# A change to a kernel

A Trainium2 kernel in raw Bass. Each change is traced through the code before it is run; then its result is given, and at the end why.

## The inputs

From the reference program:

~~~python
D_MODEL = 1024
BATCH = 1
SEQ = 512
DEPTH = 2
N_META = 16
MLA_HEADS = 8
Q_LORA = 384
KV_LORA = 256
QK_NOPE = 64
QK_ROPE = 32
V_HEAD = 64
ROPE_THETA = 10000.0
Q_BLOCK = 128
HG_HEADS = 4
HG_KDIM = 128
HG_VDIM = 128
HG_CHUNK = 64
D_FF = 2816
EPS = 1e-6
NEG_BIG = -1e30
F_MIN = 1e-20
MLA_WIDTH = MLA_HEADS * V_HEAD
HG_FWIDTH = HG_HEADS * HG_KDIM
HG_WIDTH = HG_HEADS * HG_VDIM
IN_SPLITS = (Q_LORA, KV_LORA, QK_ROPE, HG_FWIDTH, HG_FWIDTH, HG_WIDTH, HG_WIDTH, D_MODEL, D_MODEL)
D_IN = sum(IN_SPLITS)
DEPTH_2 = 1
SSM_WIDTH = D_MODEL // 2
SSM_GROUP = 16
SSM_GROUPS = SSM_WIDTH // SSM_GROUP
SSM_STATE = 64
N_HEADS = 8
HEAD_DIM = 64
ATTN_WIDTH = N_HEADS * HEAD_DIM
KV_DIM = HEAD_DIM
IDX_HEADS = 4
IDX_DIM = 64
INDEX_TOPK = 256
N_BRANCH = 2
D_FF_2 = -(-8 * D_MODEL // (3 * 256)) * 256
RMS_EPS = 1e-6
DT_MIN = 1e-3
DT_MAX = 1e-1
IN_SIZES = (SSM_WIDTH, ATTN_WIDTH, KV_DIM, KV_DIM, IDX_HEADS * IDX_DIM, IDX_DIM, IDX_HEADS, N_BRANCH * D_MODEL)
def setup_inputs(seed=0):
    out = dict(first_inputs(seed))
    for name, value in second_inputs(seed + 1).items():
        if name != "x":
            out[name + "_2"] = value
    return out
def setup_inputs(seed=0):
    import zlib
    import numpy as np
    out = dict(_drawn_inputs(seed))
    spreads = {}
    factors = {'ffn1_norm': 3.308,
     'mix_norm': 3.058,
     'q_norm': 8.0,
     'kv_norm': 8.0,
     'hg_lb_raw': 2.827,
     'hg_norm': 4.759,
     'ffn2_norm': 3.972,
     'norm1_g_2': 4.723,
     'A_re_2': 64.0,
     'A_im_2': 36.392,
     'log_dt_2': 36.976,
     'B_re_2': 51.296,
     'B_im_2': 51.168,
     'C_re_2': 51.352,
     'C_im_2': 51.816,
     'b_glu_2': 44.317,
     'q_norm_g_2': 8.0,
     'k_norm_g_2': 8.0,
     'idx_k_norm_g_2': 7.672,
     'norm2_g_2': 3.569}
    for name, (base, spread) in spreads.items():
        noise = np.random.default_rng([zlib.crc32(name.encode()), seed]).standard_normal(out[name].shape)
        drawn = base * np.exp(spread * noise) if base else spread * noise
        out[name] = __import__('jax').numpy.asarray(drawn.astype(out[name].dtype))
    for name, factor in factors.items():
        out[name] = (out[name] * factor).astype(out[name].dtype)
    return out
~~~

## The kernel

This version passes the check below. Parts that the changes do not touch are left out, as marked.

~~~python
from contextlib import ExitStack
import numpy as np
import concourse.bass as bass
from concourse import mybir
F32 = mybir.dt.float32
F32R = mybir.dt.float32r
I32 = mybir.dt.int32
ALU = mybir.AluOpType
ACT = mybir.ActivationFunctionType
AX = mybir.AxisListType.X
P = 128
D = 1024
KD = D // P
N_META, SEQ = 16, 512
T1 = N_META + SEQ
DEPTH = 2
EPS = 1e-6
HEADS = 8
# ... lines 19 to 22 left out
HG = 4
DFF = 2816
FT = DFF // P
SEGS = (8, 8, 6)
GRP, STATE, PCH = 32, 64, 16
CH = 8
NCH = SEQ // CH
# ... lines 30 to 36 left out
U_UKV = U_UQ + 6
U_HG = U_UKV + 8
# ... lines 39 to 57 left out
SPL, PAIRS = 4, 2
AHEAD = 3
TT1 = [(0, 16)] + [(16 + 128 * i, 128) for i in range(4)]
TT2 = [(128 * i, 128) for i in range(4)]
C_ID, C_CAUSAL, C_ROT, C_SWAP, C_BD, C_ONES = (128 * i for i in range(6))
# ... lines 63 to 67 left out
C_PH = C_KIDX + CH + 1
C_EPS = C_PH + 6
NCONST = C_EPS + 4
V_GAIN = 0
# ... lines 72 to 81 left out
    def __init__(self, eng, sem):
        self.eng, self.sem, self.base, self.count = eng, sem, 0, 0
# ... lines 84 to 87 left out
def build(nc, a, out):
    with ExitStack() as ctx:
# ... lines 90 to 97 left out
        xh = at("xh", [P, KD, T1], F32R)
        xl = at("xl", [P, KD, T1], F32R)
# ... lines 100 to 109 left out
        HF = at("HF", [P, HG, T1], F32, oa + 8 * T1 * 4)
# ... lines 111 to 113 left out
        rstd = at("rstd", [P, T1])
# ... lines 115 to 135 left out
        R = at("R", [P, 13120])
# ... lines 137 to 140 left out
        ident, causal, rotm, swap, bd64, ones = (cc(o) for o in (C_ID, C_CAUSAL, C_ROT, C_SWAP, C_BD, C_ONES))
        eps = con[:, C_EPS:C_EPS + 4]
        mask_i = con[:, C_MASK:C_MASK + 1024].bitcast(I32).rearrange("p (l t) -> p l t", l=8)
        pair = [ctx.enter_context(nc.psum_tensor(f"pair{i}", [P, 2, 512], F32)) for i in range(PAIRS)]
        aux45 = ctx.enter_context(nc.psum_tensor("aux45", [P, 2, 512], F32))
        aux67 = ctx.enter_context(nc.psum_tensor("aux67", [P, 2, 512], F32))
        bank = [aux45[:, 0, :], aux45[:, 1, :], aux67[:, 0, :], aux67[:, 1, :]]
# ... lines 148 to 150 left out
        S = {n: ctx.enter_context(nc.semaphore(n)) for n in ("apart s5v_in gate_sig gates_in split_hi split_done gemm_done evacuated norm_act x_ready ss_done rms_done rstd_ok "
                  "silu_done a_done ahi_done a_ready sig_done m_done mhi_done m_ready consts_in params_in "
                  "dve_step act_step cur_ok rot_done rope_ready rope_copied vt_done vt_copied "
                  "hg_act s5_pre kd_ready lv_done merged_lv kq_ready kht_done kht_copied ds_done s_ready o_done o_evac "
                  "hgsq hgss hgrms yb_in ybhi yo_ready oth "
                  "u_perm u_out u_in s5_par tab_ok wt_done wt_copied mk_done mk_copied toep_in x_done z_ok zs_done st_ok "
# ... lines 157 to 163 left out
        def U(l, k, i=0):
            return (B2 + k if l is None else l * LAYER + k) + i * 4
        def apart(eng):
            eng.sem_inc(S["apart"], 1)
        def halves(ap, th):
            return ap.rearrange("p (a t) -> p a t", a=2)
        def psum_pair(k, th):
            return pair[k % PAIRS][:, :, 0:th]
# ... lines 172 to 175 left out
        ROPED = (SQ, SQA, A32)
        HSQ, HRMS = (SQ, SQA), (GS, SG)
# ... lines 178 to 183 left out
        vtok = R[:, 8448:11008].rearrange("p (c v) -> p c v", c=5)
        oT = R[:, 11008:13120].rearrange("p (j t) -> p j t", j=4)
# ... lines 186 to 208 left out
        WW = [W, spare[:, 0:1024].rearrange("p (g k c) -> p g k c", g=8, k=CH)]
        EE = [E, R[:, 5120:6272].rearrange("p (g k c) -> p g k c", g=8, k=CH + 1)]
        bt = spare[:, 1024:2080]
        WT = R[:, 9344:10368].rearrange("p (g r) -> p g r", g=8)
        TO = R[:, 10368:11392].rearrange("p (g r) -> p g r", g=8)
        MK = R[0:PCH, 11392:12416].rearrange("p (g r) -> p g r", g=8)
# ... lines 215 to 224 left out
        relb = [ybuf, z_out]
        negq = [negr[:, 64 * i * (i + 1):64 * (i + 1) * (i + 2)] for i in range(4)]
        negm = [negt[:, 64 * i * (i + 1):64 * (i + 1) * (i + 2)] for i in range(4)]
# ... lines 228 to 260 stand in the diff
                return 0, 0, None
            return st - c0, st + sz - c0, causalr[:, :] if sz == P else causal[0:sz, 0:sz]
        def mask2(i, c0, c1):
# ... lines 264 to 266 left out
        def _(sp):
            def load(l, k, src, kt, i=0):
                sp.wait_ge(S["gemm_done"], U(l, k, i) + 1)
                apart(sp)
                sp.dma_start(raw[:, k % SPL, 0:kt * P].rearrange("p (k m) -> p k m", k=kt), src).then_inc(raw_loaded[k % SPL], 16)
            def cols(w, l, k0, kt, c0):
                if l is None:
                    v = w[k0 * P:(k0 + kt) * P, :].rearrange("(k p) m -> p k m", p=P)
# ... lines 275 to 321 left out
        def _(pool):
            pool.sem_inc(S["gemm_done"], SPL)
            pool.sem_inc(S["evacuated"], PAIRS)
# ... lines 325 to 354 left out
            def tables(b):
                for tab, na, nb, xr, xi, kn in ((WW[b % 2], 0, 1, Dr, Di, CH), (EE[b % 2], 2, 3, Cr, Ci, CH + 1)):
                    for g0, n in ((0, 8),) if kn == CH else ((0, 4), (4, 4)):
                        sh = [P, n, kn, PCH]
                        gs = slice(8 * b + g0, 8 * b + g0 + n)
                        part, t = tab[:, g0:g0 + n], bt[:, 0:n * kn * PCH].rearrange("p (g k c) -> p g k c", g=n, k=kn)
# ... lines 361 to 364 left out
                        add = nc.gpsimd.tensor_tensor(part, part, t, ALU.add)
# ... lines 366 to 380 left out
            for _ in first:
                pass
            for b in range(4):
# ... lines 384 to 389 left out
                for _ in tables(b + 1) if b < 3 else ():
                    pass
            run(None, U_GLU, [4] * 4, 1)
            run(None, U_PROJ2, [4] * 4, 4)
            run(None, U_WO2, [KD] * 4, 2)
# ... lines 395 to 406 stand in the diff
                        norm_sum(*sums)
                    for n, (w, x) in enumerate(((wh, xs[0]), (wh, xs[1]), (wl, xs[0]))):
                        for h in range(2):
# ... lines 410 to 416 stand in the diff
                for h in range(2):
                    mm = nc.tensor.matmul(pa[:, h, 0:T // 2], ones, tm(SQA)[:, h * (T // 2):(h + 1) * (T // 2)],
                                          start=True, stop=True)
                mm.then_inc(S["ss_done"], 1)
            def ffn(l, ub, fi, x0, T, nrm):
                th = T // 2
                k, f0 = ub, 0
                for g, nf in enumerate(SEGS):
                    peel = 0
                    if g == 0:
                        peel = 1
                        for j in range(4):
                            gemm(l, k + j, KD, (xh, xl), th,
                                 ready=(lambda kk: (S["x_ready"], x0 + kk + 1)) if j == 0 else None,
                                 sums=(nrm, T) if j == 0 else None)
                    with pe.Fori(0, nf // 2 - peel) as i:
                        for j in range(4):
                            gemm(l, k + 4 * peel + j, KD, (xh, xl), th, i)
                    k += 2 * nf
                    with pe.Fori(0, KD // 4) as i:
                        for j in range(4):
                            gemm(l, k + j, nf, (ah, al), th, i,
                                 ready=(lambda kk, f0=f0: (S["a_ready"], fi * FT + f0 + kk + 1)) if j == 0 else None)
                    k += KD
                    f0 += nf
            def proj(l, ub, y, th, yr):
                with pe.Fori(0, KD // 4) as i:
                    for j in range(4):
                        gemm(l, ub + j, 4, y, th, i, ready=(lambda kk: (S["yo_ready"], yr + kk + 1)) if j == 0 else None)
            def wo(l, ub, th, m0):
                with pe.Fori(0, KD // 4) as i:
# ... lines 448 to 454 stand in the diff
                    i, h = divmod(n, HEADS)
# ... lines 456 to 467 stand in the diff
                        if msk is not None:
                            mm = nc.tensor.matmul(b[0:sz, m0:m1], identr[:, :] if sz == P else ident[0:sz, 0:sz], msk, start=False, stop=True)
                    mm.then_inc(sm["s_done"], 1)
# ... lines 471 to 477 stand in the diff
                    i, h = divmod(n, HEADS)
# ... lines 479 to 498 stand in the diff
                        ks, kn = tt[x]
                        mm = nc.tensor.matmul(bank[3][0:sz, h * 64:h * 64 + 64], ptbuf[n % 2][0:kn, x, 0:sz], v_of(x, kn, h),
                                              start=(x == 0), stop=(x == i))
                    mm.then_inc(sm["pv_done"], 1)
                def turn_out(i):
                    st, sz = tt[i]
                    pe.wait_ge(sm["osb_ok"], base * len(tt) + i + 1)
                    round_free()
                    for j in range(4):
                        mm = nc.tensor.transpose(bank[2][:, j * 128:j * 128 + sz], osb[0:sz, j * 128:(j + 1) * 128], ident[0:sz, 0:sz])
                    mm.then_inc(sm["pt_done"], 1)
                scores(0)
                for n in range(A.n):
                    if n + 1 < A.n:
                        scores(n + 1)
# ... lines 514 to 519 stand in the diff
                        turn_out((n - 2) // HEADS)
                values(A.n - 1)
                turn_out(len(tt) - 1)
            def v_turns(src, base):
                for i, (st, sz) in enumerate(TT1):
                    r = base + i
                    if i >= 2:
                        pe.wait_ge(S["vt_copied"], r - 1)
                    for j in range(4):
                        mm = nc.tensor.transpose(bank[2 + i % 2][0:sz, j * 128:(j + 1) * 128], src(j, st, sz), ident)
                    mm.then_inc(S["vt_done"], 1)
            with pe.Fori(0, DEPTH) as l:
# ... lines 532 to 534 left out
                for j in range(KQ + KKV):
                    gemm(l, U_C + j, KD, (xh, xl), th, ready=(lambda kk: (S["x_ready"], xb + kk + 1)) if j == 0 else None,
                         sums=(xb + KD, T1) if j == 0 else None)
# ... lines 538 to 543 left out
                def rotate(u, pa=aux45, src=SG):
                    pe.wait_ge(S["evacuated"], U(l, u) + 1 + PAIRS)
                    for h in range(2):
                        mm = nc.tensor.matmul(pa[:, h, 0:th], rotm, tm(src)[:, h * th:(h + 1) * th], start=True, stop=True)
                    mm.then_inc(S["rot_done"], 1)
                rotate(U_C + 5)
                gemm(l, U_UQ + 4, KQ, (ah, al), th)
                gemm(l, U_UQ + 5, KQ, (ah, al), th)
                for j in range(8):
                    if j == 1:
                        rotate(U_UQ + 4, aux45, GS)
                    if j == 2:
                        rotate(U_UQ + 5, aux67)
                    gemm(l, U_UKV + j, KKV, (ah[:, KQ:KQ + KKV, :], al[:, KQ:KQ + KKV, :]), th,
# ... lines 558 to 572 stand in the diff
                    nl = sz.bit_length()
                    for m in range(nl):
                        if m or i == 0:
# ... lines 576 to 578 left out
                        for h in range(HG):
# ... lines 580 to 583 left out
                            mm = nc.tensor.matmul(bank[lv % 2][0:sz, h * 128:h * 128 + n], lt, rt, start=True, stop=True)
                        mm.then_inc(S["lv_done"], 1)
# ... lines 586 to 594 left out
                    for h in range(HG):
                        mm = nc.tensor.transpose(bank[3][0:sz, h * 128:(h + 1) * 128], kh[:, h, 0:sz], ident)
                    mm.then_inc(S["kht_done"], 1)
                    pe.wait_ge(S["merged_lv"], l * LEVELS + lv)
                    for h in range(HG):
                        mm = nc.tensor.matmul(bank[2][:, h * 128:h * 128 + sz], vtok2[0:sz, i, h * 128:(h + 1) * 128],
                                              attnT[0:sz, h, 0:sz], start=True, stop=(i == 0))
                        if i > 0:
                            mm = nc.tensor.matmul(bank[2][:, h * 128:h * 128 + sz], Sst[:, h, :], qt[:, h, 0:sz],
                                                  start=False, stop=True)
                    mm.then_inc(S["o_done"], 1)
                    pe.wait_ge(S["kht_copied"], l * 5 + i + 1)
                    for h in range(HG):
                        mm = nc.tensor.matmul(bank[3][:, h * 128:(h + 1) * 128], khT[0:sz, h, :],
                                              vtok2[0:sz, i, h * 128:(h + 1) * 128], start=True, stop=True)
                    mm.then_inc(S["ds_done"], 1)
                def hg_sum(h):
# ... lines 612 to 614 left out
                    for x in range(2):
                        mm = nc.tensor.matmul((aux45, aux67)[h % 2][:, x, 0:th], ones, tm(HSQ[h % 2])[:, x * th:(x + 1) * th],
# ... lines 617 to 621 left out
                for h in range(HG):
                    for x in range(2):
                        gemm(l, U_PROJ + 2 * h + x, 4, (ah[:, 0:4, :], al[:, 0:4, :]), th,
                             ready=(lambda kk: (S["yo_ready"], l * 8 + kk + 1)) if h == x == 0 else None)
# ... lines 626 to 723 left out
        def _(act):
# ... lines 725 to 732 left out
            def ahead(l, k, i=0, turns=1):
                kts = KT2 if l is None else KT1 + KT1[:AHEAD]
                if k + AHEAD < len(kts):
                    first = 0 if turns > 1 else 4 * i if isinstance(i, int) else 0
                    n = {kts[k + AHEAD + first + 4 * t] for t in range(turns)}
                    assert len(n) == 1
                    hi(l, k + AHEAD, i, P * n.pop())
# ... lines 740 to 775 left out
            def residual(l, ub, nrm, gain, T):
                for m in range(KD):
                    act.wait_ge(S["evacuated"], U(l, ub + m) + 1 + PAIRS)
# ... lines 779 to 781 left out
            def store(l, ub, nrm, gain, T):
                for m in range(KD):
                    ahead(l, ub + m)
                    act.wait_ge(S["evacuated"], U(l, ub + m) + 1 + PAIRS)
                    act.dma_start(out[m * P:(m + 1) * P, :], hT[:, m, N_META:T1]).then_inc(S["stored"], 16)
            def gate(l, ub, g, T, sets):
                act.wait_ge(S["evacuated"], U(l, ub + g) + 1 + PAIRS)
                nc.scalar.activation(gst[:, g % 2, 0:T], gst[:, g % 2, 0:T], ACT.Sigmoid).then_inc(S["gate_sig"], 1)
                act.wait_ge(S["gate_sig"], sets * (2 * KD) + g + 1)
                act.dma_start(gscr[g, :, 0:T], gst[:, g % 2, 0:T]).then_inc(gate_stored[g % 2], 16)
                ahead(l, ub + g)
            def gates_back(l, ub, T, dst, sets):
                for x in range(2):
                    act.wait_ge(gate_stored[x], sets * (KD * 16) + KD * 16)
                act.wait_ge(S["gemm_done"], U(l, ub + 2 * KD) + SPL)
                act.dma_start(dst, gscr[:, :, 0:T].rearrange("m p t -> p m t")).then_inc(S["gates_in"], 16)
            def merged(l, ub, T, m0):
                for m in range(KD):
                    act.wait_ge(S["m_done"], m0 + m + 1)
                    nc.scalar.activation(mh[:, m, 0:T], tm(MB[m % 2], T), ACT.Copy).then_inc(S["mhi_done"], 1)
                    ahead(l, ub + m)
            def v_copies(dst, base):
                for i, (st, sz) in enumerate(TT1):
                    act.wait_ge(S["vt_done"], base + i + 1)
                    nc.scalar.activation(dst[0:sz, i, :], bank[2 + i % 2][0:sz, :], ACT.Copy).then_inc(S["vt_copied"], 1)
            def attention(A, base, between=None):
                tt, sm = A.tt, A.sem
                for n in range(A.n):
                    i, h = divmod(n, HEADS)
                    st, sz = tt[i]
# ... lines 812 to 822 stand in the diff
                        between(n)
            act.wait_ge(S["params_in"], 16)
            for m in range(KD):
# ... lines 826 to 828 left out
                prep(hT[:, m, :], vec[:, V_GAIN + m:V_GAIN + m + 1], xh[:, m, :], T1, SQ2[m % 2])
# ... lines 830 to 836 left out
            with act.Fori(0, DEPTH) as l:
# ... lines 838 to 840 left out
                for j in range(KQ + KKV):
                    act.wait_ge(S["evacuated"], U(l, U_C + j) + 1 + PAIRS)
                    prep(ckr[:, j, :], pcur[:, j:j + 1], ah[:, j, :], T1)
                    ahead(l, U_C + j)
                rms(nb + 1, T1, QLORA, rstd_q, aux45, 1, QK ** -0.5)
                rms(nb + 2, T1, KVLORA, rstd_kv, aux67)
                for j in range(1 + 6 + 8):
                    ahead(l, U_C + 5 + j)
                    if j == 6:
                        act.wait_ge(S["rope_ready"], 3 * l + 1)
                        nc.scalar.activation(kT[64:96, :, :], tm(ROPED[0])[64:96, :].unsqueeze(1).broadcast_to([ROPE, HEADS, T1]),
                                             ACT.Copy).then_inc(S["rope_copied"], 1)
                    if j in (9, 10):
                        act.wait_ge(S["rope_ready"], 3 * l + j - 7)
                        for x in range(4):
                            ins = nc.scalar.activation(qT[64:96, 4 * (j - 9) + x, :], tm(ROPED[j - 8])[32 * x:32 * x + 32, :], ACT.Copy)
# ... lines 857 to 864 stand in the diff
                            for j in range(4):
                                nc.scalar.activation(x[:, j, :], x[:, j, :], ACT.Silu).then_inc(S["hg_act"], 1)
                    if n == HG_SIG:
                        act.wait_ge(S["evacuated"], U(l, U_HG + 12) + PAIRS)
                        for j in range(4):
                            nc.scalar.activation(HK[:, j, :], HF[:, j, :], ACT.Sigmoid, scale=-1.0)
                            nc.scalar.activation(HF[:, j, :], HF[:, j, :], ACT.Sigmoid).then_inc(S["hg_act"], 1)
                attention(at1, l, hg_inputs)
                v_copies(vtok2, l * 10 + 5)
                lv = g = 0
                for i, (st, sz) in enumerate(TT1):
# ... lines 876 to 886 left out
                    nc.scalar.activation(HQ[:, :, st:st + sz], bank[2].rearrange("p (h t) -> p h t", h=HG)[:, :, 0:sz],
                                         ACT.Copy, scale=128 ** -0.5).then_inc(S["o_evac"], 1)
                def hg_square(h):
                    nc.scalar.activation(tm(HSQ[h % 2]), HQ[:, h, :], ACT.Square).then_inc(S["hgsq"], 1)
                def hg_rms(h):
                    act.wait_ge(S["hgss"], l * HG + h + 1)
                    nc.scalar.activation(halves(tm(HRMS[h % 2]), T1), (aux45, aux67)[h % 2][:, :, 0:T1 // 2], ACT.Sqrt,
                                         scale=1.0 / 128, bias=eps[:, 0:1]).then_inc(S["hgrms"], 1)
# ... lines 895 to 898 left out
                for j in range(4):
                    nc.scalar.activation(ah[:, j, :], oT[:, j, :], ACT.Copy).then_inc(S["oth"], 1)
# ... lines 901 to 916 left out
            for m in range(KD):
                if m >= 2:
                    act.wait_ge(S["x_ready"], X2 + m - 1)
                nc.scalar.activation(tm(SQ2[m % 2], SEQ), hT[:, m, N_META:T1], ACT.Square,
                                     scale=vec[:, V_GAIN + 48 + m:V_GAIN + 49 + m]).then_inc(S["norm_act"], 1)
# ... lines 922 to 978 left out
            def rows_of_chunk(b):
                act.wait_ge(S["wt_done"], b + 1)
                for x in range(2):
                    ins = nc.scalar.activation(WT[:, 4 * x:4 * x + 4, :], bank[x].rearrange("p (g r) -> p g r", g=4), ACT.Copy)
# ... lines 983 to 988 left out
            for b in range(4):
                act.wait_ge(S["s5_pre"], 4 + b)
                nc.scalar.activation(tmp[:, 0:512], tmp[:, 0:512], ACT.Sin, scale=-1.0, bias=con[:, C_PH + 5:C_PH + 6])
                nc.scalar.activation(tmp[:, 512:1024], tmp[:, 512:1024], ACT.Sin,
                                     scale=con[:, C_PH + 4:C_PH + 5]).then_inc(S["act_step"], 1)
# ... lines 994 to 1008 left out
            def s5_out(n):
                if n < 4:
                    y_out(3, 2 * n, 2 * n + 2)
                if n == 4:
                    for x in range(2):
                        act.wait_ge(gate_stored[x], (DEPTH * KD + KD) * 16)
                    act.wait_ge(S["gemm_done"], U(None, U_GLU) + SPL)
# ... lines 1016 to 1027 left out
                if 0 <= j < 4:
                    act.wait_ge(S["evacuated"], U(None, U_GLU + j) + 1 + PAIRS)
                    nc.scalar.activation(glu[j % 3], glu[j % 3], ACT.Sigmoid, bias=vec[:, V_BG + j:V_BG + j + 1]).then_inc(S["gl_sig"], 1)
                    ahead(None, U_GLU + j)
                j = n - GLU_AT - 4
                if 0 <= j < 4:
                    act.wait_ge(S["gl_in"], 4 + j + 1)
                    nc.scalar.activation(ah[:, 4 + j, 0:SEQ], glu[j % 3], ACT.Copy).then_inc(S["gl_hi"], 1)
# ... lines 1036 to 1042 stand in the diff
            residual(None, U_WO2, n2 + 1, lambda m: vec[:, V_GAIN + 64 + m:V_GAIN + 65 + m], SEQ)
            ffn(None, U_F3, 2 * DEPTH, SEQ, None, None, store)
            act.wait_ge(S["stored"], 16 * KD)
        @block.vector
# ... lines 1047 to 1055 stand in the diff
                    v.tensor_copy(tm(SQA, T), tm(sq, T))
                else:
                    v.tensor_tensor(tm(SQA, T), tm(SQA, T), tm(sq, T), ALU.add)
                return v.scalar_tensor_tensor(lo, src, gain, hi.bitcast(F32), ALU.mult, ALU.subtract).then_inc(S["x_ready"], 1)
            def inv_rms(n, T, dst):
                dve.wait_ge(S["rms_done"], n + 1)
                v.reciprocal(dst[:, 0:T], dst[:, 0:T]).then_inc(S["rstd_ok"], 1)
                dve.wait_ge(S["rstd_ok"], n + 1)
            def add_residual(l, k, m, factor, T, i=0):
                dve.wait_ge(S["gemm_done"], U(l, k, i) + 1 + SPL)
                hm = hT[:, m, T1 - T:T1] if isinstance(m, int) else hT[:, bass.ds(m, 1), T1 - T:T1].rearrange("p o t -> p (o t)")
                v.scalar_tensor_tensor(halves(hm, T // 2), psum_pair(k, T // 2), factor, halves(hm, T // 2),
                                       ALU.mult, ALU.add).then_inc(S["evacuated"], 1)
# ... lines 1069 to 1073 left out
            def ffn(l, ub, fi, T, factor, last):
                k, f0, th = ub, 0, T // 2
                apart(dve)
                for g, nf in enumerate(SEGS):
                    with dve.Fori(0, nf // 2) as i:
                        for j in range(2):
# ... lines 1080 to 1083 left out
                            dve.wait_ge(S["evacuated"], U(l, k + 2 * j + 1, i) + 1 + PAIRS)
# ... lines 1085 to 1098 left out
            def gate(l, ub, g, T, sets, scale):
                if g >= 2:
                    dve.wait_ge(gate_stored[g % 2], sets * (KD * 16) + g // 2 * 16)
                evac(l, ub + g, gst[:, g % 2, 0:T], scale, T // 2)
            def gated(l, k, m, gates, T):
                evac(l, k, gates[:, m, :], gates[:, m, :], T // 2)
            def merged(l, ub, gates, T, m0):
# ... lines 1106 to 1108 left out
                for m in range(KD):
# ... lines 1110 to 1112 left out
                    evac(l, ub + m, buf, gates[:, KD + m, :], T // 2)
                    dve.wait_ge(S["evacuated"], U(l, ub + m) + 1 + PAIRS)
                    v.tensor_tensor(buf, buf, gates[:, m, :], ALU.add).then_inc(S["m_done"], 1)
# ... lines 1116 to 1151 stand in the diff
                    step(v.reciprocal(rinv[0:sz, i % 2, :], rsum[0:sz, i % 2, :]))
                    v.tensor_tensor(osb[0:sz, :].rearrange("p (h d) -> p h d", h=HEADS),
                                    bank[3][0:sz, :].rearrange("p (h d) -> p h d", h=HEADS),
                                    rinv[0:sz, i % 2, :].unsqueeze(2).broadcast_to([sz, HEADS, 64]), ALU.mult).then_inc(sm["osb_ok"], 1)
                def copy_out(i):
                    st, sz = tt[i]
                    ctr["r"] += 1
                    dve.wait_ge(sm["pt_done"], rbase + ctr["r"])
                    v.tensor_copy(out_to[:, :, st:st + sz], bank[2].rearrange("p (j t) -> p j t", j=4)[:, :, 0:sz]).then_inc(sm["pt_copied"], 1)
                    dve.wait_ge(sm["pt_copied"], rbase + ctr["r"])
                row_max(0)
# ... lines 1163 to 1168 stand in the diff
                    if n >= 1 and (n - 1) % HEADS == HEADS - 1:
                        normalise((n - 1) // HEADS)
                    if n >= 2 and (n - 2) % HEADS == HEADS - 1:
                        copy_out((n - 2) // HEADS)
                normalise(len(tt) - 1)
                copy_out(len(tt) - 1)
            dve.wait_ge(S["params_in"], 16)
            for m in range(KD):
                if m >= 1:
                    dve.wait_ge(S["x_ready"], m)
                prep(m, hT[:, m, :], vec[:, V_GAIN + m:V_GAIN + m + 1], xh[:, m, :], xl[:, m, :], T1, m == 0, SQ2[m % 2])
# ... lines 1180 to 1202 left out
            with dve.Fori(0, DEPTH) as l:
# ... lines 1204 to 1227 left out
                for j in range(4):
                    dve.wait_ge(S["gemm_done"], U(l, U_UQ + j) + 1 + SPL)
                    v.tensor_tensor(halves(qT[0:64, 2 * j, :], th), psum_pair(U_UQ + j, th)[0:64], halves(rstd_q[0:64, :], th), ALU.mult)
                    v.tensor_tensor(halves(qT[0:64, 2 * j + 1, :], th), psum_pair(U_UQ + j, th)[64:128], halves(rstd_q[64:128, :], th),
                                    ALU.mult).then_inc(S["evacuated"], 1)
                rope(0)
                evac(l, U_UQ + 4, tm(GS), rstd_q, th)
                evac(l, U_UQ + 5, tm(SG), rstd_q, th)
                for j in range(4):
                    dve.wait_ge(S["gemm_done"], U(l, U_UKV + j) + 1 + SPL)
                    v.tensor_tensor(halves(kT[0:64, 2 * j, :], th), psum_pair(U_UKV + j, th)[0:64], halves(rstd_kv[0:64, :], th), ALU.mult)
                    v.tensor_tensor(halves(kT[0:64, 2 * j + 1, :], th), psum_pair(U_UKV + j, th)[64:128], halves(rstd_kv[64:128, :], th),
                                    ALU.mult).then_inc(S["evacuated"], 1)
                    if j == 0:
                        rope(1, aux45, GS)
                    if j == 1:
                        rope(2, aux67)
                dve.wait_ge(S["rope_copied"], 3 * l + 3)
                apart(dve)
# ... lines 1247 to 1262 stand in the diff
                lv = 0
                for i, (st, sz) in enumerate(TT1):
                    nl = sz.bit_length()
                    def blk(x, m, st=st, sz=sz):
                        return x[:, :, st:st + sz].rearrange("p h (b m) -> p h b m", m=m)
                    def merge(m, n, sz=sz):
# ... lines 1269 to 1272 left out
                        dst = attnT[0:sz, :, 0:sz]
                        msk = mask_i[0:sz, m:m + 1, 0:sz]
                        src = bank[n % 2][0:sz, :].rearrange("p (h t) -> p h t", h=HG)
                        if m == 0:
                            v.copy_predicated(dst, msk.broadcast_to([sz, HG, sz]), src[:, :, 0:sz]).then_inc(S["merged_lv"], 1)
                        else:
                            hm = 1 << (m - 1)
                            nb_ = sz // (2 * hm)
                            v.copy_predicated(dst.rearrange("p h (b m) -> p h b m", m=2 * hm)[:, :, :, hm:],
                                              msk.rearrange("p o (b m) -> p o b m", m=2 * hm)[:, :, :, hm:].broadcast_to([sz, HG, nb_, hm]),
                                              src[:, :, 0:sz // 2].rearrange("p h (b m) -> p h b m", m=hm)).then_inc(S["merged_lv"], 1)
# ... lines 1284 to 1317 left out
                    else:
                        for h in range(HG):
                            ins = v.scalar_tensor_tensor(Sst[:, h, :], Sst[:, h, :], HF[:, h, st + sz - 1:st + sz], ds[:, h, :], ALU.mult, ALU.add)
# ... lines 1321 to 1546 left out
                    v.tensor_copy(halves(glu[j % 3], th), psum_pair(U_GLU + j, th)).then_inc(S["evacuated"], 1)
# ... lines 1548 to 1566 left out
GAINS = ("ffn1_norm", "mix_norm", "ffn2_norm")
# ... lines 1568 to 1615 left out
    parts = [cols(n[k][l]) for l in range(DEPTH) for k in GAINS] + [cols(n["final_norm"]), cols(n["norm1_g_2"][0]), cols(n["norm2_g_2"][0])]
# ... lines 1617 to 1639 left out
~~~

## The check

Each version is built for the chip and then run in the instruction-level simulator with its race detector on. The run must end, and the outputs must be finite and agree with the reference within bounds. A version can fail by a data race, a semaphore race, a deadlock, NaN or inf, wrong values, a read of memory that it has not written, or a refusal by the build. The simulator fills memory that was never written with NaN and refuses most reads of bytes that still belong to an earlier tile.

## Change 1, to the kernel above

~~~diff
--- before.py
+++ after.py
@@ -228,33 +228,42 @@
         gates1 = gat[:, :].rearrange("p (m t) -> p m t", t=T1)
         gates2 = gat[:, 0:2 * KD * SEQ].rearrange("p (m t) -> p m t", t=SEQ)
         hgv = [gst[:, 0, :], gst[:, 1, :], negt[:, 0:T1], negt[:, T1:2 * T1]]
-        HG_SILU, HG_SIG, HG_F = 23, 33, 35
+        HG_SILU, HG_SIG, HG_F = 23, 32, 34
+        HG_WHOLE = (0, 24, 33)
         EARLY = 8
         SKIP_AT, GLU_AT, PROJ_AT = 9, 15, 23
-        def hg_units(n):
-            return range(n * 16 // at1.n, (n + 1) * 16 // at1.n)
+        def hg_slices(n):
+            if n >= 39:
+                return 0, 0
+            x = ((1, 2), (1, 2), (1, 1))[n % 3]
+            return (KD, x[0] + x[1]) if n in HG_WHOLE else x
+        def hg_done(n, slot):
+            before = sum(sum(hg_slices(x)) for x in range(n))
+            return (before + sum(hg_slices(n)[:slot + 1])) // KD
+        def hg_ends(n, slot):
+            return range(hg_done(n, 0) if slot else hg_done(n - 1, 1) if n else 0, hg_done(n, slot))
         pbuf = [tmp[:, i * T1:(i + 1) * T1] for i in range(2)]
         ptbuf = [tmp[:, 2 * T1 + i * 640:2 * T1 + (i + 1) * 640].rearrange("p (c t) -> p c t", c=5) for i in range(2)]
         osb = tmp[:, 2336:2848]
         class Attn:
-            def __init__(self, tt, name):
+            def __init__(self, tt, name, sets):
                 self.tt, self.n = tt, len(tt) * HEADS
+                self.sets = sets
                 self.sem = {}
                 for s in "s_done max_done p_done pt_done pt_copied pv_done osb_ok".split():
                     self.sem[s] = ctx.enter_context(nc.semaphore(f"{name}_{s}"))
-                self.rounds = []
-                self.last = {}
+                self.chunks = []
                 for step in range(self.n):
                     i = step // HEADS
-                    ch = [c for c in range(i + 1) if tt[c][1] == 128]
-                    small = [c for c in range(i + 1) if tt[c][1] < 128]
-                    rr = [ch + small] if len(ch + small) <= 4 else [ch, small]
-                    for r in rr:
-                        self.rounds.append((step, r))
-                    self.last[step] = len(self.rounds)
-        at1, at2 = Attn(TT1, "mla"), Attn(TT2, "dsa")
+                    self.chunks.append([c for c in range(i + 1) if tt[c][1] == 128] + [c for c in range(i + 1) if tt[c][1] < 128])
+            def score(self, n):
+                return self.sets[n % 2]
+            def turned(self, n, x, rows, sz):
+                return bank[2][0:rows, x * 128:x * 128 + sz] if x < 4 else self.score(n)[0:rows, 1, 384:384 + sz]
+        at1 = Attn(TT1, "mla", (aux45, pair[1]))
+        at2 = Attn(TT2, "dsa", (aux45[:, 0:1, :], aux45[:, 1:2, :]))
         def rounds_until(A, n):
-            return A.last[n] + sum(1 for i in range(len(A.tt)) if HEADS * i + HEADS + 1 < n)
+            return n + 1 + sum(1 for i in range(len(A.tt)) if HEADS * i + HEADS + 1 < n)
         def mask1(i, c0, c1):
             st, sz = TT1[i]
             if c1 <= st:
@@ -395,12 +404,14 @@
             ffn(None, U_F3)
         @block.tensor
         def _(pe):
-            def gemm(l, k, kt, xs, th, i=0, ready=None, t0=0, sums=None):
-                pe.wait_ge(S["split_done"], U(l, k, i) + 1)
-                pe.wait_ge(S["evacuated"], U(l, k, i) + 1)
+            def gemm(l, k, kt, xs, th, i=0, ready=None, t0=0, sums=None, part=None, alone=False):
+                part = range(kt) if part is None else part
+                if part[0] == 0:
+                    pe.wait_ge(S["split_done"], U(l, k, i) + 1)
+                    pe.wait_ge(S["evacuated"], U(l, k, i) + (PAIRS if alone else 1))
                 s = k % SPL
-                pp = pair[k % PAIRS]
-                for kk in range(kt):
+                pp = pair[0 if alone else k % PAIRS]
+                for kk in part:
                     if ready is not None:
                         pe.wait_ge(*ready(kk))
                     if sums is not None and kk == kt - 1:
@@ -410,7 +421,8 @@
                             mm = nc.tensor.matmul(pp[:, h, 0:th], w[:, s, kk * P:(kk + 1) * P],
                                                   x[:, kk, t0 + h * th:t0 + (h + 1) * th],
                                                   start=(kk == 0 and n == 0), stop=(kk == kt - 1 and n == 2))
-                mm.then_inc(S["gemm_done"], 1)
+                if part[-1] == kt - 1:
+                    mm.then_inc(S["gemm_done"], 1)
             def norm_sum(t, T, pa=aux45):
                 pe.wait_ge(S["consts_in"], 16)
                 pe.wait_ge(S["x_ready"], t)
@@ -448,7 +460,7 @@
                     for j in range(4):
                         gemm(l, ub + j, KD, (mh, ml), th, i,
                              ready=(lambda kk: (S["m_ready"], m0 + kk + 1)) if j == 0 else None)
-            def attention(A, base, lhs_q, rhs_k, v_of, mask_of, between=None):
+            def attention(A, base, lhs_q, rhs_k, v_of, mask_of, between=None, after=None):
                 tt, sm = A.tt, A.sem
                 ctr = {"r": 0}
                 def scores(n):
@@ -456,12 +468,14 @@
                     st, sz = tt[i]
                     K = st + sz
                     wide = K > 512
-                    back = 1 if wide or (n >= 1 and tt[(n - 1) // HEADS][0] + 128 > 512) else 2
-                    if n >= back:
-                        pe.wait_ge(sm["p_done"], base * A.n + n - back + 1)
+                    if n >= 2:
+                        pe.wait_ge(sm["p_done"], base * A.n + n - 1)
+                        if len(A.chunks[n - 2]) > 4:
+                            pe.wait_ge(sm["pt_copied"], base * (A.n + len(tt)) + rounds_until(A, n - 2))
                     if h == 0 and A is at2:
                         pe.wait_ge(S["negm_ok"], i + 1)
-                    parts = [(bank[n % 2], 0, K)] if not wide else [(bank[0], 0, K // 2), (bank[1], K // 2, K)]
+                    to = A.score(n)
+                    parts = [(to[:, 0, :], 0, K)] if not wide else [(to[:, 0, :], 0, K // 2), (to[:, 1, :], K // 2, K)]
                     for b, c0, c1 in parts:
                         mm = nc.tensor.matmul(b[0:sz, 0:c1 - c0], lhs_q(h, st, sz), rhs_k(h, c0, c1), start=True, stop=mask_of(i, c0, c1)[2] is None)
                         m0, m1, msk = mask_of(i, c0, c1)
@@ -471,7 +485,7 @@
                 def round_free():
                     r = ctr["r"]
                     if r:
-                        pe.wait_ge(sm["pt_copied"], base * (len(A.rounds) + len(tt)) + r)
+                        pe.wait_ge(sm["pt_copied"], base * (A.n + len(tt)) + r)
                         apart(pe)
                     ctr["r"] += 1
                 def turn(n):
@@ -479,20 +493,17 @@
                     st, sz = tt[i]
                     pe.wait_ge(sm["p_done"], base * A.n + n + 1)
                     apart(pe)
-                    for step, chunks in A.rounds:
-                        if step != n:
-                            continue
-                        round_free()
-                        for x, c in enumerate(chunks):
-                            ks, kn = tt[c]
-                            mm = nc.tensor.transpose(bank[2][0:kn, x * 128:x * 128 + sz], pbuf[n % 2][0:sz, ks:ks + kn], ident[0:sz, 0:sz])
-                        mm.then_inc(sm["pt_done"], 1)
+                    round_free()
+                    for x, c in enumerate(A.chunks[n]):
+                        ks, kn = tt[c]
+                        mm = nc.tensor.transpose(A.turned(n, x, kn, sz), pbuf[n % 2][0:sz, ks:ks + kn], ident[0:sz, 0:sz])
+                    mm.then_inc(sm["pt_done"], 1)
                 def values(n):
                     i, h = divmod(n, HEADS)
                     st, sz = tt[i]
                     if h == 0 and (i > 0):
                         pe.wait_ge(sm["osb_ok"], base * len(tt) + i)
-                    pe.wait_ge(sm["pt_copied"], base * (len(A.rounds) + len(tt)) + rounds_until(A, n))
+                    pe.wait_ge(sm["pt_copied"], base * (A.n + len(tt)) + rounds_until(A, n))
                     if i == 0:
                         apart(pe)
                     for x in range(i + 1):
@@ -514,6 +525,8 @@
                     if between is not None:
                         between(n)
                     turn(n)
+                    if after is not None:
+                        after(n)
                     if n >= 1:
                         values(n - 1)
                     if n >= 2 and (n - 2) % HEADS == HEADS - 1:
@@ -558,15 +571,20 @@
                          ready=(lambda kk: (S["x_ready"], xb + KD + KQ + kk + 1)) if j == 0 else None)
                 pe.wait_ge(S["evacuated"], U(l, U_HG) + PAIRS)
                 v_turns(lambda j, st, sz: vT[:, j, st:st + sz], l * 10)
-                def hg_inputs(n):
-                    for q in hg_units(n):
-                        gemm(l, U_HG + q, KD, (xh, xl), th)
+                hg_at = [0]
+                def hg_slice(n, slot):
+                    for _ in range(hg_slices(n)[slot]):
+                        q, kk = divmod(hg_at[0], KD)
+                        gemm(l, U_HG + q, KD, (xh, xl), th, part=(kk,), alone=True)
+                        hg_at[0] += 1
                 pe.wait_ge(S["rope_copied"], 3 * l + 3)
                 pe.wait_ge(S["vt_copied"], l * 10 + 5)
                 attention(at1, l, lambda h, st, sz: qT[:, h, st:st + sz], lambda h, c0, c1: kT[:, h, c0:c1],
-                          lambda x, kn, h: vtok[0:kn, x, h * 64:h * 64 + 64], mask1, hg_inputs)
+                          lambda x, kn, h: vtok[0:kn, x, h * 64:h * 64 + 64], mask1,
+                          lambda n: hg_slice(n, 0), lambda n: hg_slice(n, 1))
+                assert hg_at[0] == 16 * KD
                 pe.wait_ge(S["evacuated"], U(l, U_GATE) + PAIRS)
-                pe.wait_ge(at1.sem["pt_copied"], (l + 1) * (len(at1.rounds) + len(TT1)))
+                pe.wait_ge(at1.sem["pt_copied"], (l + 1) * (at1.n + len(TT1)))
                 v_turns(lambda j, st, sz: hgv[j][:, st:st + sz], l * 10 + 5)
                 lv = 0
                 for i, (st, sz) in enumerate(TT1):
@@ -812,11 +830,11 @@
                     K = st + sz
                     act.wait_ge(sm["max_done"], base * A.n + n + 1)
                     if n >= 2:
-                        act.wait_ge(sm["pt_done"], base * (len(A.rounds) + len(tt)) + rounds_until(A, n - 2))
+                        act.wait_ge(sm["pt_done"], base * (A.n + len(tt)) + rounds_until(A, n - 2))
                     if K > 512:
-                        src, dst = aux45[0:sz, :, 0:K // 2], pbuf[n % 2][0:sz, 0:K].rearrange("p (a t) -> p a t", a=2)
+                        src, dst = A.score(n)[0:sz, :, 0:K // 2], pbuf[n % 2][0:sz, 0:K].rearrange("p (a t) -> p a t", a=2)
                     else:
-                        src, dst = bank[n % 2][0:sz, 0:K], pbuf[n % 2][0:sz, 0:K]
+                        src, dst = A.score(n)[0:sz, 0, 0:K], pbuf[n % 2][0:sz, 0:K]
                     nc.scalar.activation(dst, src, ACT.Exp, bias=nmx[0:sz, n:n + 1],
                                          accum_out=rsum[0:sz, i % 2, h:h + 1]).then_inc(sm["p_done"], 1)
                     if between is not None:
@@ -857,8 +875,9 @@
                         ins.then_inc(S["rope_copied"], 1)
                 v_copies(vtok, l * 10)
                 def hg_inputs(n):
-                    for q in hg_units(n):
-                        ahead(l, U_HG + q)
+                    for slot in range(2):
+                        for q in hg_ends(n, slot):
+                            ahead(l, U_HG + q)
                     if n == HG_SILU:
                         act.wait_ge(S["evacuated"], U(l, U_HG + 8) + PAIRS)
                         for x in (HQ, HGT):
@@ -1036,7 +1055,7 @@
                 if PROJ_AT + 1 <= n < PROJ_AT + 1 + KD:
                     ahead(None, U_PROJ2 + n - PROJ_AT - 1)
             attention(at2, 0, s5_out)
-            act.wait_ge(at2.sem["pt_copied"], len(at2.rounds) + len(TT2))
+            act.wait_ge(at2.sem["pt_copied"], at2.n + len(TT2))
             for j in range(4):
                 nc.scalar.activation(ah[:, j, 0:SEQ], oT[:, j, 0:SEQ], ACT.Copy).then_inc(S["oth"], 1)
             merged(None, U_PROJ2 + KD, SEQ, DEPTH * KD)
@@ -1047,9 +1066,9 @@
         def _(dve):
             step = Seq(dve, S["dve_step"])
             v = nc.vector
-            def evac(l, k, dst, scale, th, i=0):
+            def evac(l, k, dst, scale, th, i=0, alone=False):
                 dve.wait_ge(S["gemm_done"], U(l, k, i) + 1 + SPL)
-                v.tensor_tensor(halves(dst, th), psum_pair(k, th), halves(scale, th), ALU.mult).then_inc(S["evacuated"], 1)
+                v.tensor_tensor(halves(dst, th), psum_pair(0 if alone else k, th), halves(scale, th), ALU.mult).then_inc(S["evacuated"], 1)
             def prep(t, src, gain, hi, lo, T, first, sq=SQ):
                 dve.wait_ge(S["norm_act"], t + 1)
                 if first:
@@ -1116,36 +1135,33 @@
                     if m >= 1:
                         lo(m - 1)
                 lo(KD - 1)
-            def attention(A, base, out_to, between=None):
+            def attention(A, base, out_to, between=None, before=None):
                 tt, sm = A.tt, A.sem
-                rbase = base * (len(A.rounds) + len(tt))
+                rbase = base * (A.n + len(tt))
                 ctr = {"r": 0}
                 def row_max(n):
                     i, h = divmod(n, HEADS)
                     st, sz = tt[i]
                     K = st + sz
                     dve.wait_ge(sm["s_done"], base * A.n + n + 1)
-                    src = aux45[0:sz, :, 0:K // 2] if K > 512 else bank[n % 2][0:sz, 0:K]
+                    src = A.score(n)[0:sz, :, 0:K // 2] if K > 512 else A.score(n)[0:sz, 0, 0:K]
                     v.tensor_reduce(nmx[0:sz, n:n + 1], src, mybir.AxisListType.XY if K > 512 else AX, ALU.max, negate=True).then_inc(sm["max_done"], 1)
                 def copies(n):
                     i, h = divmod(n, HEADS)
                     st, sz = tt[i]
-                    for stp, chunks in A.rounds:
-                        if stp != n:
-                            continue
-                        ctr["r"] += 1
-                        dve.wait_ge(sm["pt_done"], rbase + ctr["r"])
-                        if n >= 2:
-                            dve.wait_ge(sm["pv_done"], base * A.n + n - 1)
-                        full = [c for c in chunks if tt[c][1] == 128]
-                        if full:
-                            ins = v.tensor_copy(ptbuf[n % 2][:, full[0]:full[-1] + 1, 0:sz],
-                                                bank[2].rearrange("p (c t) -> p c t", c=4)[:, 0:len(full), 0:sz])
-                        if len(full) < len(chunks):
-                            kn = tt[chunks[-1]][1]
-                            x = len(chunks) - 1
-                            ins = v.tensor_copy(ptbuf[n % 2][0:kn, chunks[-1], 0:sz], bank[2][0:kn, x * 128:x * 128 + sz])
-                        ins.then_inc(sm["pt_copied"], 1)
+                    chunks = A.chunks[n]
+                    ctr["r"] += 1
+                    dve.wait_ge(sm["pt_done"], rbase + ctr["r"])
+                    if n >= 2:
+                        dve.wait_ge(sm["pv_done"], base * A.n + n - 1)
+                    full = [c for c in chunks if tt[c][1] == 128]
+                    if full:
+                        ins = v.tensor_copy(ptbuf[n % 2][:, full[0]:full[-1] + 1, 0:sz],
+                                            bank[2].rearrange("p (c t) -> p c t", c=4)[:, 0:len(full), 0:sz])
+                    if len(full) < len(chunks):
+                        kn = tt[chunks[-1]][1]
+                        ins = v.tensor_copy(ptbuf[n % 2][0:kn, chunks[-1], 0:sz], A.turned(n, len(chunks) - 1, kn, sz))
+                    ins.then_inc(sm["pt_copied"], 1)
                 def normalise(i):
                     st, sz = tt[i]
                     dve.wait_ge(sm["pv_done"], base * A.n + (i + 1) * HEADS)
@@ -1163,6 +1179,8 @@
                 for n in range(A.n):
                     if n + 1 < A.n:
                         row_max(n + 1)
+                    if before is not None:
+                        before(n)
                     copies(n)
                     if between is not None:
                         between(n)
@@ -1247,16 +1265,18 @@
                 for j in range(4):
                     evac(l, U_UKV + 4 + j, vT[:, j, :], rstd_kv, th)
                 hg_dst = [x[:, j, :] for x in (HQ, HGT, HF) for j in range(4)] + hgv
+                def hg_evac(n, slot):
+                    for q in hg_ends(n, slot):
+                        evac(l, U_HG + q, hg_dst[q], rstd[:, :], th, alone=True)
                 def hg_inputs(n):
-                    for q in hg_units(n):
-                        evac(l, U_HG + q, hg_dst[q], rstd[:, :], th)
+                    hg_evac(n, 1)
                     if HG_F <= n < HG_F + 4:
                         j = n - HG_F
                         dve.wait_ge(S["hg_act"], l * 12 + 8 + j + 1)
                         step(v.tensor_scalar(HF[:, j, :], HF[:, j, :], pcur[:, 9 + j:10 + j], pcur[:, 5 + j:6 + j], ALU.mult, ALU.add))
                         v.tensor_scalar(HF[:, j, :], HF[:, j, :], 1e-20, None, ALU.max)
                         step(v.tensor_scalar(HK[:, j, :], HK[:, j, :], pcur[:, 9 + j:10 + j], None, ALU.mult))
-                attention(at1, l, oT, hg_inputs)
+                attention(at1, l, oT, hg_inputs, lambda n: hg_evac(n, 0))
                 def due(lv):
                     if lv >= 3 and lv % 2 == 1 and lv // 2 - 1 < 2 * KD:
                         gate(l, U_GATE, lv // 2 - 1, T1, l, rstd[:, :])
~~~

### Trace

1. The hunks in order.
 - Constants: HG_SIG 33→32, HG_F 35→34; `hg_units` gives way to `hg_slices/hg_done/hg_ends`. `Attn` gains `sets`, `score`, `turned`; rounds become one per step.
 - `gemm`: `part`, `alone` (pair[0] only, `evacuated` wait of PAIRS).
 - PE attention: scores go to `A.score(n)`, with new p_done and pt_copied waits; `turn` makes one round; an `after` hook is added.
 - PE `hg_slice`; the pt_copied total before `v_turns`.
 - ACT: pt_done count, Exp source, `ahead` via `hg_ends`; the final at2 wait.
 - DVE: `evac(alone)`, `row_max`, `copies`, the `before` hook, `hg_evac`.

2. Slice total. at1.n = 40. Steps 0..38: 13 each of residues 0, 1, 2. Ordinary sums are 3, 3, 2, giving 13·8 = 104. HG_WHOLE = 0, 24, 33, all residue 0, each replaced by 8+3 = 11, adding 8 apiece: 104+24 = 128 = 16·8. `assert hg_at[0] == 16 * KD` holds. Step 39 adds nothing.

3. `hg_ends`, n=0: slot 0 has hg_done(0,0)=8//8=1, so range(0,1); slot 1 has 11//8=1, so range(1,1). n=1: before 11, slot 0 12//8=1, slot 1 14//8=1. n=2: 15, 16, so slot 1 gives range(1,2). The slices are consecutive, so each unit ends in exactly one slot. A slot of 8 finishes at most one unit unless it starts aligned: n=24 has before = 8·8+8 = 72; slot 0 reaches 80, ending unit 9. n=33 has before = 11·8+16 = 104; slot 0 reaches 112, ending unit 13.

4. Does `gemm` with `part=(kk,)` stay ordered with a single PSUM pair? At kk=0 it waits `evacuated >= U + PAIRS`, meaning every earlier unit is evacuated; the counter begins at PAIRS. Unit 0 of HG therefore waits for all UKV evacuations. `gemm_done` is raised once, when `part[-1] == kt-1`. Start is at kk==0,n==0 for each h (separate banks), stop at kk==7,n==2. Scores and transposes in between use other banks, so no start clears these bits.
 split_done is waited for at kk==0 only; w slot s stays in use until gemm_done, and its refills gate on gemm_done.

5. Deadlock between PE and DVE? Unit q's first slice needs unit q−1's evacuation. In PE order at step n: scores(n+1), slot 0, turn(n), slot 1, values(n−1). On DVE: row_max(n+1), `before` = evac of slot 0's ends, copies(n), `between` = evac of slot 1's ends.
 - If slot 0 of step n ends a unit and then begins another within the same slot: PE waits on evac, DVE has done row_max(n+1), whose s_done is already issued; evac follows. Fine.
 - Slot 1 starting a unit after slot 0 ended one: DVE's evac precedes copies(n). Fine.
 - Slot 1 ending and beginning inside itself: DVE must pass copies(n), which needs pt_done from turn(n) (issued) and pv_done n−1, i.e. values(n−2), issued in step n−1. Fine.
 - The first slot of step n+1 after slot 1 ended: DVE reaches it after copies(n); PE has scores(n+2) first, needing p_done n+1, which needs max_done from row_max(n+1), ahead of it. Fine.

6. ACT's `ahead` at step n: hi waits for raw loads and, it seems, for free split slots; the old loop also ran it at the step of its unit, after Exp(n). Lines 733–739 show `hi(l,k+AHEAD)`, its body left out. It supplies unit q+3 at unit q's ending; unit q+1 is then already prepared. Exp(n) waits pt_done for n−2. PE at step n slot 0 needing split_done of unit q+1 has been fed at q−2's end, a step several earlier, except at whole steps: n=24 ends units 8 (at 23: 61..64→ before(23)=70, 72) and 9; unit 9 needs split from unit 6's end. Fine.

7. HG_SILU=23 on ACT waits `evacuated >= U(HG+8)+PAIRS`: units 0..7 evacuated. The cumulative count through step 22: step 0 is 11, steps 1..22 hold 8·7 + 3 (21) + 3 (22) = 62, minus step 0's 3 already counted: steps 0..20 = 56, 21→59, 22→62, plus 8 = 70. Through step 23: 72, so unit 8 ends at 72 and unit 7 (index) ends at 64, in step 21. Fine: it is 8 units done.
 HG_SIG=32 needs units 0..11, count 96. Through step 32: 11 triples 88 + 16 = 104. 96 is reached before: through 29, 80+16=96. Fine. HG_F=34: DVE waits hg_act 8+j+1, issued by ACT at step 32 after Exp(32), ahead of DVE's step 34. ACT's step 32 needs evacuations at or before step 29. No cycle.
 
8. hgv destinations: units 12, 13 write gst, 14, 15 negt. gst[:,0/1] as earlier. Unit 15 ends at 128 in step 38; `v_turns` waits U_GATE + PAIRS. Its source is covered.

9. Now PSUM banks. at1's even steps use aux45 (bank[0],[1]); odd ones pair[1]. bank[2] holds transposes, bank[3] PV. pair[0] holds HG. Is pair[1] still used by a prior unit? Question: scores(1) goes to pair[1], with n>=2 the only p_done wait.
 U_UKV+7 is at an odd or even pair; one of UKV+6, +7 sits in pair[1], and its last read is DVE's evac. PE waits `evacuated >= U(l,U_HG)+PAIRS` before `v_turns`, so all are evacuated. Closed. Afterwards, the next ordinary gemm at U_GATE waits U(l,k)+1, i.e. all but one of the earlier units evacuated; U_GATE may land on pair[1], whose last readers are Exp/row_max of step 39. PE waits `evacuated >= U(l,U_GATE)+PAIRS` and `pt_copied` for every round; p_done was waited for in turn(39). Closed, including turned(…) regions, covered by pt_copied.

10. `turned` with x==4: chunk lists of length 5 occur when i=4 (n 32..39): [1,2,3,4,0]. The 16-row chunk goes to score(n)[0:16,1,384:512], bank 1 of the same set. Scores at i=4: K=528, halves 264 each, columns 0..263; no overlap. Transposing there comes after p_done n (Exp has read). Its start bits concern columns of an already read, complete group. Columns 384+128=512 fits.
 The next write of that set is scores(n+2), waiting on pt_copied of step n when `len(A.chunks[n-2]) > 4`. So DVE's read of the bank is ordered before it. Does this wait deadlock? scores(n+2) is issued in PE step n+1, after turn(n), and copies(n) needs pv_done n−1 from values(n−2), issued. rounds_until(n) = n+1 plus turn_outs with 8i+9 < n.

11. Check that sum against the order. turn_out(i) is issued in PE step n=8i+9 after turn(n) and values(n−1), so rounds for step 10 follow it: 8i+9<10 holds. DVE's copy_out(i) comes in step n=8i+9, after copies(n). Match. The last turn_out is extra: total n + len(tt) = 45. Matches `base * (A.n + len(tt))`.
 
12. ACT Exp(n) waits pt_done rounds_until(n−2): pbuf reuse, correct. For K>512 its source is score(n)[:, :, 0:264]; pair[1] has the same [P,2,512] shape. Width 264 agrees with T1//2. In row_max, likewise.
 Does row_max(n) at n=33 and turn(32)'s aux45 write collide? Different sets. DVE reading aux45 bank 1 in copies(32) while PE writes pair[1]: separate banks.

13. at2: sets aux45[:,0:1], aux45[:,1:2]; score(n)[0:sz,0,0:K], K ≤ 512, never wide. Chunk lists have ≤4 entries, so index 1 is never touched. p_done wait is `n - 1`, meaning Exp(n−2), the old back=2. Same as before.

14. rotates, norm sums: aux45/aux67 in pre-attention are read by ACT/DVE before rope_copied, which PE waits on. For aux45 at step 0, the rms reads precede rstd use and hence evacuation. aux67[0] (bank[2]) serves v_turns, guarded by `vt_copied >= l*10+5`.

15. Semaphore races: is `evacuated` incremented by DVE only in this stretch? All printed increments here are DVE's. split_done is waited on at a unit's first slice, w read through eight slices; the `apart` increments left in `round_free` remain. The removed second round at i=4 also removes its `round_free` wait; the remaining rounds each wait on all earlier pt_copied. pt_copied covering both copies hangs on the last copy: `ins` is the 16-row copy after the full copy, both on DVE, whose queue is strict FIFO. The former split gave the 16-row copy its own round as well, and values(n) waits on one increment for two DVE instructions; the skill page warns only about a reader on the same engine with short gaps, and for i = 1 to 3 this form existed with full and small together.

16. oT and R areas: `hg_dst` HF in oa+…, unchanged destinations. Timing shifts: unit 0 now ends at step 0, earlier units began at old n*16//40 (unit 0 at step 2). HQ, HGT lie on left-out lines; the old schedule wrote them in the same attention, after rope and vT evacuations on DVE. Does HQ alias ckr or ah, which PE still reads? Unit 0's gemm follows all UKV gemms on PE in program order, and its gemm_done precedes the write. hgv on negt/gst: previous layer's reads are ordered as before; unit 12 now ends by step 33 (104), formerly about step 31. Nothing new.

17. The riskiest new access is the fifth transpose into the score set's second bank, closed by the `len(A.chunks[n - 2]) > 4` wait; next is the sliced gemm, closed by its PAIRS wait and the ends count. No fault was met in printed lines; the forecast is a pass, with residual doubt over the left-out `hi` and aliasing lines.

Verdict before the run: it passes the check (chance of passing: 77 in 100).

### Result

The version passed the check. It also gave the right result on a Trainium2 chip.

## Why change 1 passed

A near version failed with a data race:

~~~text
PsumBankConflict: PSUM bank conflict (core 0): DVE READ(aux45) and the earlier PE WRITE(aux45) both use PSUM bank 5, partitions 0-31, and nothing orders them: the earlier instruction is PE instruction #4568 and engine DVE is only synchronized with PE instructions through #4555.
Prior Instruction I-6828 :  PE Matmult out=[dt.float32@aux45_set+648:[[1024, 128], [1, 128]]] in=[dt.float32r@causalr_80_set:[[128, 128], [1, 128]], dt.float32r@identr_79_set:[[128, 128], [1, 128]]] start_tensor_calc=False stop_tensor_calc=True tile_size=(128, 128) tile_position=(0, 0)  update:S[mla_s_done]++1
[cut]
~~~

From that version to this one:

~~~diff
--- before.py
+++ after.py
@@ -471,4 +471,6 @@
                     if n >= 2:
                         pe.wait_ge(sm["p_done"], base * A.n + n - 1)
+                        if len(A.chunks[n - 2]) > 4:
+                            pe.wait_ge(sm["pt_copied"], base * (A.n + len(tt)) + rounds_until(A, n - 2))
                     if h == 0 and A is at2:
                         pe.wait_ge(S["negm_ok"], i + 1)
~~~

The weakest place is the fifth transposed chunk. For i=4, `turned` puts the 16-row chunk at `self.score(n)[0:rows, 1, 384:384 + sz]`, the second bank of step n's score set, and DVE's `copies(n)` reads it there. Two steps later `scores(n + 2)` writes that set again. Its p_done wait shows only that the Exp has read the scores; it says nothing about that copy. The `pt_copied` wait with `rounds_until(A, n - 2)` orders the copy first; for scores(34) the count is 33 + 3 = 36.

The near version lacks exactly those two lines. Its message names a PE matmul on causalr and identr at aux45+648, that is 512 + 136: the diagonal mask of the second half, since 400 − 264 = 136, updating `mla_s_done`. The DVE READ in bank 5, partitions 0-31, is likely the 16-row copy; the message does not print that instruction. DVE was synchronised with PE only through #4555, and the write is #4568.

The columns (136 to 263 against 384 to 511) are disjoint. The deciding rule, in the Trainium skill's PSUM page and in the message, is that the bank and quadrant count, not the address. The near version on a chip: not run.

The trace in hindsight. Step 10 decided it, closing the aux45 reuse with the line the near version lacks.
False:
- Step 3, "at most one unit unless it starts aligned": eight slices end exactly one, aligned or not.
- Step 5, "needs max_done from row_max(n+1)": p_done count n+1 is met by Exp(n), so row_max(n).
- Step 6, "n=24 ends units 8": unit 8 ends in step 23, at 72; step 24 ends only unit 9.
- Step 7, "ends at 64, in step 21": 56 + 8 = 64 is reached in step 20.
- Step 9, "whose last readers are Exp/row_max of step 39": `copies(39)` reads the fifth chunk out of pair[1] after them; the step's own `pt_copied` wait covers it.
- Step 16, "formerly about step 31": the old `hg_units` gave unit 12 to step 32, the same step in which it ends now.

None changes the outcome. Steps 6, 14 and 16 leaned on left-out lines; the pass settles these doubts for the simulator, and the right chip result for that run.

To carry over. When a change parks an extra transpose in a spare corner of a score bank, check that the next matmul into that bank waits for the copy out of the corner as well as for the scores' own reader, even where the columns are disjoint.
